# A change to a kernel

A Trainium2 kernel in raw Bass. Each change is traced through the code before it is run; then its result is given, and at the end why.

## The inputs

From the reference program:

~~~python
D_MODEL = 2048
BATCH = 1
SEQ = 256
DEPTH = 1
CHUNK = 64
N_META = 16
LEFT_PAD = CHUNK - N_META
Q_BLOCK = 128
MLA_HEADS = 16
Q_LORA = 512
KV_LORA = 512
QK_NOPE = 128
QK_ROPE = 64
V_HEAD = 128
MLA_WIDTH = MLA_HEADS * V_HEAD
MLA_SCALE = (QK_NOPE + QK_ROPE) ** -0.5
RET_HEADS = 8
RET_DK = 256
RET_DV = 256
RET_WIDTH = RET_HEADS * RET_DV
ROPE_BASE = 10000.0
IN_SIZES = (Q_LORA, KV_LORA, QK_ROPE, RET_HEADS * RET_DK, RET_HEADS * RET_DK, RET_WIDTH, RET_WIDTH, D_MODEL, D_MODEL)
IN_WIDTH = sum(IN_SIZES)
N_GROUPS = 4
EXPERTS_PER_GROUP = 8
N_EXPERTS = N_GROUPS * EXPERTS_PER_GROUP
TOP_K = 2
D_FF_EXPERT = 512
MOE_BLOCK = 128
ALPHA = (2.0 * DEPTH) ** 0.25
BETA = (8.0 * DEPTH) ** -0.25
LN_EPS = 1e-5
kernel_name = 'hybrid_mla_retention_hmoe_deepnorm'
_drawn_inputs = setup_inputs
def setup_inputs(seed: int = 0) -> dict:
    key = jax.random.key(seed)
    ks = jax.random.split(key, 24)
    f32 = jnp.float32
    def nrm(k, shape, scale):
        return jax.random.normal(k, shape, f32) * scale
    return {
        'x': nrm(ks[0], (BATCH, SEQ, D_MODEL), 1.0),
        'meta': nrm(ks[1], (N_META, D_MODEL), 1.0),
        'ln_in_g': 1.0 + nrm(ks[2], (D_MODEL,), 0.02),
        'ln_in_b': nrm(ks[3], (D_MODEL,), 0.02),
        'w_in': nrm(ks[4], (DEPTH, D_MODEL, IN_WIDTH), D_MODEL ** -0.5),
        'w_uq': nrm(ks[5], (DEPTH, Q_LORA, MLA_HEADS * (QK_NOPE + QK_ROPE)), Q_LORA ** -0.5),
        'w_ukv': nrm(ks[6], (DEPTH, KV_LORA, MLA_HEADS * (QK_NOPE + V_HEAD)), KV_LORA ** -0.5),
        'cq_g': 1.0 + nrm(ks[7], (DEPTH, Q_LORA), 0.02),
        'ckv_g': 1.0 + nrm(ks[8], (DEPTH, KV_LORA), 0.02),
        'ret_gn_g': 1.0 + nrm(ks[9], (DEPTH, RET_WIDTH), 0.02),
        'w_pa': nrm(ks[10], (DEPTH, MLA_WIDTH, D_MODEL), BETA * MLA_WIDTH ** -0.5),
        'w_pb': nrm(ks[11], (DEPTH, RET_WIDTH, D_MODEL), BETA * RET_WIDTH ** -0.5),
        'w_out': nrm(ks[12], (DEPTH, D_MODEL, D_MODEL), BETA * D_MODEL ** -0.5),
        'ln1_g': 1.0 + nrm(ks[13], (DEPTH, D_MODEL), 0.02),
        'ln1_b': nrm(ks[14], (DEPTH, D_MODEL), 0.02),
        'w_group': nrm(ks[15], (DEPTH, D_MODEL, N_GROUPS), D_MODEL ** -0.5),
        'b_group': nrm(ks[16], (DEPTH, N_GROUPS), 0.01),
        'w_expert': nrm(ks[17], (DEPTH, D_MODEL, N_EXPERTS), D_MODEL ** -0.5),
        'b_expert': nrm(ks[18], (DEPTH, N_EXPERTS), 0.01),
        'w1': nrm(ks[19], (DEPTH, N_EXPERTS, D_MODEL, D_FF_EXPERT), D_MODEL ** -0.5),
        'w3': nrm(ks[20], (DEPTH, N_EXPERTS, D_MODEL, D_FF_EXPERT), D_MODEL ** -0.5),
        'w2': nrm(ks[21], (DEPTH, N_EXPERTS, D_FF_EXPERT, D_MODEL), BETA * D_FF_EXPERT ** -0.5),
        'ln2_g': 1.0 + nrm(ks[22], (DEPTH, D_MODEL), 0.02),
        'ln2_b': nrm(ks[23], (DEPTH, D_MODEL), 0.02),
    }
def setup_inputs(seed=0):
    import zlib
    import numpy as np
    out = dict(_drawn_inputs(seed))
    spreads = {}
    factors = {'w_uq': 2.671,
     'cq_g': 8.0,
     'ckv_g': 8.0,
     'ret_gn_g': 32.166,
     'b_expert': 16.603,
     'ln2_g': 22.495,
     'ln2_b': 22.981,
     'b_group': 40.806}
    for name, (base, spread) in spreads.items():
        noise = np.random.default_rng([zlib.crc32(name.encode()), seed]).standard_normal(out[name].shape)
        drawn = base * np.exp(spread * noise) if base else spread * noise
        out[name] = __import__('jax').numpy.asarray(drawn.astype(out[name].dtype))
    for name, factor in factors.items():
        out[name] = (out[name] * factor).astype(out[name].dtype)
    return out
~~~

## The kernel

This version passes the check below. Parts that the changes do not touch are left out, as marked.

~~~python
from contextlib import ExitStack
import concourse.bass as bass
from concourse import mybir
F32 = mybir.dt.float32
F32R = mybir.dt.float32r
I32 = mybir.dt.int32
U32 = mybir.dt.uint32
ALU = mybir.AluOpType
ACT = mybir.ActivationFunctionType
AXX = mybir.AxisListType.X
P = 128
D_MODEL = 2048
# ... lines 13 to 38 left out
U = 2048
RING1 = 4
RING2 = 8
HELD = 4
# ... lines 43 to 53 left out
def need(eng, sem, value):
    if not isinstance(value, int) or value > 0:
# ... lines 56 to 68 left out
def moe_trunk(nc, ins, out):
# ... lines 70 to 72 left out
    def place(name, shape, at, dtype=F32):
        size = 4
        for s in shape[1:]:
            size *= s
        assert base + at + size <= end, (name, base + at + size, end)
        return nc.alloc_sbuf_tensor_at(name, shape, dtype, offset=base + at)
    def sem(name):
        return ctx.enter_context(nc.semaphore(name))
    with ctx:
        raw1 = place("raw1", [P, RING1, U], 0)
        wl = place("wl", [P, RING1, U], 0, F32R)
        wh = place("wh", [P, RING1, U], 65536, F32R)
# ... lines 85 to 129 left out
        st = place("st", [P, 2, 3 * P], R0 + 6144)
# ... lines 131 to 214 left out
        s_pv = sem("s_pv")
        s_oa = sem("s_oa")
        s_g = sem("s_g")
        s_m = sem("s_m")
        s_dec = sem("s_dec")
        s_sig = sem("s_sig")
        s_sil = sem("s_sil")
        s_vt = sem("s_vt")
        s_rkr = sem("s_rkr")
        s_rqr = sem("s_rqr")
        s_task = sem("s_task")
        s_vn = sem("s_vn")
        s_std = sem("s_std")
        s_on = sem("s_on")
        s_ob = sem("s_ob")
        s_mt = sem("s_mt")
        s_mth = sem("s_mth")
        s_mtl = sem("s_mtl")
        w_in, w_uq, w_ukv = ins["w_in"][0], ins["w_uq"][0], ins["w_ukv"][0]
        w_pa, w_pb, w_out = ins["w_pa"][0], ins["w_pb"][0], ins["w_out"][0]
        def rows(w, u, c0, width=512):
            return w[512 * u:512 * (u + 1), bass.ds(c0, width)].rearrange("(k p) n -> p k n", p=P)
        def unit_view(t, slot, width=512):
            return t[:, slot, 0:4 * width].rearrange("p (k n) -> p k n", k=4)
        CONSTS = [(lng[:, :], ins["ln_in_g"]), (lnb[:, :], ins["ln_in_b"]), (ones[:, :], ins["ones"])]
        LATE = [(cg[:, 0, :], ins["cq_g"]), (cg[:, 1, :], ins["ckv_g"]), (rot[:, :], ins["rot"]),
                (cos_a[:, :], ins["cos_a"]), (sin_a[:, :], ins["sin_a"]), (cos_b[:, :], ins["cos_b"]),
                (sin_b[:, :], ins["sin_b"]), (gng[:, :], ins["ret_gn_g"])]
        N_CONST, N_LATE = len(CONSTS), len(LATE)
        XR = (10, 22)
        X_SPLIT = [sum(y not in XR for y in range(x)) for x in range(25)]
        PAIRS = N_EXP // 2
        SCRATCH_ROWS = 2 * SEQ
        OUTSIDE = 4 * SCRATCH_ROWS
# ... lines 249 to 254 stand in the diff
        yt = place("yt", [P, KD, SEQ], 115712)
        hx = place("hx", [P, KF, 2 * SLOTS], 163840, F32R)
        hx2 = place("hx2", [P, KF, 2 * SLOTS], 131072, F32R)
        yall = place("yall", [P, D_MODEL], 165888)
        ln1g = place("ln1g", [P, D_MODEL], 191488)
        ln1b = place("ln1b", [P, D_MODEL], 183296)
        wr = place("wr", [P, KD, N_GROUPS + N_EXP], 199680)
        g1t = place("g1t", [P, KD], 201984)
        b1t = place("b1t", [P, KD], 202048)
        lgt = place("lgt", [N_GROUPS + N_EXP, SEQ], 199680)
        gwr = place("gwr", [P, KD, N_GROUPS + N_EXP], 202112)
        wsum = place("wsum", [P, 2, N_GROUPS + N_EXP], 204416)
        wsumb = place("wsumb", [P, 2, N_GROUPS + N_EXP], K0 + 3968)
        lraw = place("lraw", [P, TT, N_GROUPS + N_EXP], K0 + 4256)
        negmu = place("negmu", [P, TT], K0 + 4576)
        yrow = place("yrow", [P, TT, 2, D_MODEL], 32768)
        acc = yrow[:, :, 0, :]
        selt = place("selt", [P, SEQ], 133120)
        identr = place("identr", [P, P], 134144, F32R)
        evens = [place("even_hi", [P, D_MODEL], 174080, F32R), place("even_lo", [P, D_MODEL], 135168, F32R)]
        ln2g = place("ln2g", [P, D_MODEL], 196608)
        ln2b = place("ln2b", [P, D_MODEL], 65536 + 2 * 8192)
        M0 = 183296
        ab = place("ab", [P, 2, FF], M0)
        sg = place("sg", [P, 4 * SLOTS], M0 + 4096)
        hv = place("hv", [P, KF, SLOTS], M0 + 5120)
        zeros = place("zeros", [P, 4 * SLOTS], M0 + 5120)
        pg = place("pg", [P, TT, 2 * SLOTS], M0 + 11712, F32R)
        pd = place("pd", [P, TT, 2, 2 * SLOTS], M0 + 7168)
        wdc = place("wdc", [P, TT, 2, 2], M0 + 9216)
        wd = place("wd", [P, TT, N_EXP, 2], M0 + 9248)
        rk_ = place("rk_", [P, TT, N_EXP + 2], M0 + 9760)
        wt = place("wt", [P, TT, N_EXP], M0 + 10048)
        asg = place("asg", [P, TT, N_EXP], M0 + 10304)
# ... lines 289 to 299 left out
        before = place("before", [P, P], K0 + 3072)
# ... lines 301 to 321 left out
        s_xl1 = sem("s_xl1")
# ... lines 323 to 332 left out
        s_raw2 = [sem(f"s_raw2_{i}") for i in range(RING2)]
        s_wh2 = sem("s_wh2")
        s_wl2 = sem("s_wl2")
# ... lines 336 to 347 left out
        s_gt = sem("s_gt")
        s_xg = sem("s_xg")
        s_yc = sem("s_yc")
        s_yh = sem("s_yh")
        s_ye = [sem(f"s_ye{i}") for i in range(2)]
        s_scat = [sem(f"s_scat{i}") for i in range(2)]
        s_all = sem("s_all")
        s_zt = sem("s_zt")
        s_zs = sem("s_zs")
        s_st = sem("s_st")
        s_stc = sem("s_stc")
        s_own = sem("s_own")
        s_cmb = sem("s_cmb")
        s_yy = sem("s_yy")
        s_y = [sem(f"s_y{i}") for i in range(2 * TT)]
        s_ln2 = sem("s_ln2")
        s_fin = sem("s_fin")
        s_next = sem("s_next")
        s_l2 = sem("s_l2")
        s_acc = sem("s_acc")
        s_ln2b = sem("s_ln2b")
        s_sum = sem("s_sum")
        s_mean = sem("s_mean")
        s_sq2 = sem("s_sq2")
        s_res = sem("s_res")
        w1, w3, w2 = ins["w1"][0], ins["w3"][0], ins["w2"][0]
        def split_units(turn, x):
            return (24 - len(XR)) * (turn + x // 24) + X_SPLIT[x % 24] - 1
        def own_rows(par):
            return slice(SLOTS * par, SLOTS * (par + 1))
        def other_rows(par):
            return slice(SLOTS * (1 - par), SLOTS * (2 - par))
        def whole(turn, x):
            return x % 24 in XR or (isinstance(turn, int) and 24 * turn + x == 0)
        def slot2(x):
# ... lines 383 to 388 stand in the diff
            return [*range(4), *range(4, 20)] if first else [*range(-4, 20)]
        def step(x, first):
            return x if first and x < 4 else x + 4
        G_AT = (4, 6, 8, 10, 16, 18, 20, 22)
        FIRST_BANK = (7, 6, 5, 4, 3, 2, 1, 7)
        G_FIRST = (8, 9, 10, 11, 16, 18, 20, 22)
        LAST_BANK = (0, 1, 6, 7)
        FINAL_BANK = ((2, 3, 4, 5), LAST_BANK)
        routed = []
        def sync_experts(sp):
            def load(turn, x, src):
                n = 24 * turn + x if isinstance(turn, int) else None
                if n is not None and n < RING2:
                    if n < 4:
                        sp.wait_ge(s_ob, 2 * RET_PAIRS + 1)
                    else:
                        sp.wait_ge(s_wused, N_UNITS)
                else:
                    if n == RING2:
                        sp.wait_ge(s_zt, 1)
                        for r in range(SCRATCH_ROWS // P):
                            sp.dma_start(yscr[P * r:P * (r + 1), :].rearrange("p (b c) -> p b c", c=4 * SLOTS),
                                         zeros[:, :].unsqueeze(1).broadcast_to([P, KD // 2, 4 * SLOTS])).then_inc(s_zs, 16)
                        sp.wait_ge(s_h1, TT)
                        sp.wait_ge(s_lg, 1)
                        sp.dma_start(ln2g[:, :], ins["ln2_g"].broadcast_to([P, D_MODEL])).then_inc(s_ln2, 16)
                    done(sp, turn, x - RING2)
                sp.dma_start(unit_view(raw2, slot2(x)) if len(src.shape) == 3 else raw2[:, slot2(x), :],
                             src).then_inc(s_raw2[slot2(x)], 16)
            def up(turn, x, w, e):
                v = w[bass.ds(e, 1), :, :].rearrange("a (p k) n -> p (a k) n", p=P)
                for u in range(4):
                    load(turn, x + u, v[:, 4 * u:4 * u + 4, :])
            def down(turn, x, e):
# ... lines 423 to 436 left out
            def one_round(turn, rounds):
# ... lines 438 to 443 left out
                for t in range(TT):
                    for r in range(2):
                        if isinstance(turn, int):
# ... lines 447 to 475 left out
                pool.dma_start(dst[:, :], src.rearrange("a (k p) -> p (a k)", p=P),
                               allow_slow_non_contiguous=True).then_inc(s_c2, 16)
            nc.gpsimd.iota(tokm[:, :], [[P, TT]], -OUTSIDE, 1,
                           allow_small_or_imprecise_dtypes=True).then_inc(s_tok, 1)
        def pool_experts(pool):
            def scatter(filled, par):
                pool.wait_ge(s_h1, TT)
                pool.wait_ge(s_ye[par], filled)
                pool.indirect_dma_start(yscr[:, :], bass.IndirectOffsetOnAxis(dest[0:SLOTS, par:par + 1], 0),
                                        yall[own_rows(par), :], None, bounds_check=SCRATCH_ROWS - 1,
                                        oob_is_err=False).then_inc(s_scat[par], 16)
            def pairs(first, end):
                with pool.Fori(first, end) as p:
                    scatter(p, 0)
                    scatter(p, 1)
            pool.wait_ge(s_h1, TT)
            nc.gpsimd.memset(zeros[:, :], 0.0).then_inc(s_zt, 1)
            pool.wait_ge(s_zs, 16 * (SCRATCH_ROWS // P))
            def rows_there(rounds):
                for par in range(2):
                    pool.wait_ge(s_scat[par], 16 * PAIRS * rounds - 16)
                if not isinstance(rounds, int):
                    pool.wait_ge(s_used2, 24 * PAIRS * rounds - 4)
                nc.gpsimd.tensor_tensor(marks[:, 5:6], half[:, 0:1], half[:, 0:1], ALU.mult).then_inc(s_all, 1)
            pairs(1, PAIRS)
            pool.wait_ge(s_nx, 1)
            more = pool.value_load(nxi[0:1, 0:1], min_val=0, max_val=ROUNDS - 1)
            rows_there(1)
            with pool.If(more > 0):
                with pool.Fori(0, more) as r:
                    pairs(PAIRS * (r + 1), PAIRS * (r + 2))
                    rows_there(r + 2)
        def scalar_experts(act):
            def hi(turn, x):
# ... lines 510 to 520 stand in the diff
                                     ps[:, bank or 7 - q % 2, :].rearrange("p (k a c) -> p k a c", k=2, a=2),
                                     ACT.Copy).then_inc(s_xg, 1)
            def copy_up(turn, x, j, v):
                done(act, turn, x)
                need(act, s_hm, j)
                nc.scalar.activation(ab[:, v, :], ps[:, v, :], ACT.Copy).then_inc((s_ac, s_bc)[v], 1)
            def sigmoid(j):
                act.wait_ge(s_hm, j + 1)
                nc.scalar.activation(sg[:, :], ps[:, 6, 0:4 * SLOTS], ACT.Sigmoid).then_inc(s_sg, 1)
            def outputs(turn, x, j, par, before_):
                done(act, turn, x)
                need(act, s_scat[par], 16 * before_)
                r = own_rows(par)
                nc.scalar.activation(yall[r, :].rearrange("p (b c) -> p b c", b=4), ps[r, 2:6, :],
                                     ACT.Copy, scale=wsc[r, par:par + 1]).then_inc(s_yc, 1)
            def last_outputs(turn):
                for c in range(2):
                    b = LAST_BANK[2 * c]
                    if c == 0:
                        done(act, turn, 23)
                        need(act, s_scat[1], 16 * turn)
                    h = slice(D_MODEL // 2 * c, D_MODEL // 2 * (c + 1))
                    r = own_rows(1)
                    nc.scalar.activation(yall[r, h].rearrange("p (b c) -> p b c", b=2), ps[r, b:b + 2, :],
                                         ACT.Copy, scale=wsc[r, 1:2]).then_inc((s_yh, s_yc)[c], 1)
            def pair(turn, par, first=False, early=None, last=False, rounds=None):
                for x in body(first):
                    k = step(x, first)
                    if k == 11:
# ... lines 550 to 556 stand in the diff
                    if k == 9 and early:
                        early()
                    if k == 0 and not first:
                        sigmoid(2 * turn - 1)
                    if k == 3:
                        copy_up(turn, x, 2 * turn, 0)
                    if k == 7 and not first:
                        outputs(turn, x, 2 * turn - 1, 1, turn - 1)
                    if k == 12 and not early:
                        sigmoid(2 * turn)
                    if k == 15:
                        copy_up(turn, x, 2 * turn + 1, 0)
                    if k == (23 if last else 19):
                        outputs(turn, x, 2 * turn, 0, turn)
                    if k == 20 and last:
                        sigmoid(2 * turn + 1)
                    if k == 10 and last:
                        act.wait_ge(s_st, rounds)
                        nc.scalar.activation(identr[:, :], ident[:, :], ACT.Copy)
                        nc.scalar.activation(selt[:, :], ps[:, 7, 0:SEQ], ACT.Copy, scale=1.0 / ALPHA).then_inc(s_stc, 1)
                    if k in (1, 10) and last:
                        nc.scalar.activation(evens[k == 1][:, :].rearrange("q (p k) -> q k p", k=KD),
                                             (xh1, xl1)[k == 1][:, 1, :, :].bitcast(F32), ACT.Copy).then_inc(s_own, 1)
                    for q in range(8):
                        if k == (G_FIRST if first else G_AT)[q] and not last:
                            gathered(turn + 1, 1 - par, q)
            def one_round(turn, rounds, early=None):
                if not early:
                    for q in range(8):
                        gathered(turn, 0, q)
                    for x in range(HELD):
                        hi(turn, x)
                pair(turn, 0, first=True, early=early)
                pair(turn + 1, 1)
                with act.Fori(1, PAIRS // 2 - 1) as i:
                    pair(turn + 2 * i, 0)
                    pair(turn + 2 * i + 1, 1)
                pair(turn + PAIRS - 2, 0)
                pair(turn + PAIRS - 1, 1, last=True, rounds=rounds)
                last_outputs(turn + PAIRS - 1)
            def weights_exp():
                for n in range(2):
                    act.wait_ge(s_r1, n + 1)
                    dst = eg if n == 0 else ex
                    nc.scalar.activation(dst[:, :, :], dst[:, :, :], ACT.Exp).then_inc(s_r2, 1)
            hi(0, 1)
            for t in range(TT):
# ... lines 604 to 613 stand in the diff
            with act.If(more > 0):
                with act.Fori(0, more) as r:
                    one_round(PAIRS * (r + 1), r + 2)
            act.wait_ge(s_acc, 1)
            nc.scalar.activation(yrow[:, 0, 1, :], acc[:, 0, :], ACT.Identity, accum_out=mv[:, 0, 0:1]).then_inc(s_sum, 1)
            act.wait_ge(s_mean, 1)
            nc.scalar.activation(yrow[:, 0, 1, :], acc[:, 0, :], ACT.Square, bias=negmu[:, 0:1],
                                 accum_out=mv[:, 0, 1:2]).then_inc(s_sq2, 1)
        def vector_experts(dve, own):
            for t in range(TT):
                s = nc.vector.bn_aggr(mv[:, t, :], bst[:, t, :, :].rearrange("p a b -> p (a b)"))
            own.after(s)
            nc.vector.tensor_scalar_add(var[:, 0:2], mv[:, 0:2, 1], EPS).then_inc(s_var, 1)
            own.after(nc.vector.tensor_scalar_mul(negmu[:, :], mv[:, 0:2, 0], -1.0))
            dve.wait_ge(s_c2, 16 * 12)
            dve.wait_ge(s_yt, 4)
            for t in range(TT):
                s = nc.vector.scalar_tensor_tensor(mrg[:, t, :], mrg[:, t, :], negmu[:, t:t + 1], ln1g[:, :],
                                                   ALU.add, ALU.mult)
            own.after(s)
            dve.wait_ge(s_rstd, 2 * RET_PAIRS + 4)
            def stream(t):
                nc.vector.scalar_tensor_tensor(mrg[:, t, :], mrg[:, t, :], rstd[:, t:t + 1], ln1b[:, :], ALU.mult,
                                               ALU.add).then_inc(s_h1, 1)
            def stream_rest(t):
                dve.wait_ge(s_xh1, t + 1)
                nc.vector.tensor_tensor(xl1[:, t, :, :], mrg[:, t, :].rearrange("q (p k) -> q k p", k=KD),
                                        xh1[:, t, :, :].bitcast(F32), ALU.subtract).then_inc(s_xl1, 1)
            def lo(turn, x):
# ... lines 643 to 649 stand in the diff
            def b3(v, n):
                return v.unsqueeze(2).broadcast_to([P, TT, n])
            def first_max(values, n, oh, tmp, top):
                own.after(nc.vector.tensor_reduce(top, values, AXX, ALU.max))
                own.after(nc.vector.tensor_tensor(tmp, values, b3(top, n), ALU.is_ge))
                own.after(nc.vector.scalar_tensor_tensor(tmp, tmp, -64.0, order[:, 0:n].unsqueeze(1).broadcast_to([P, TT, n]),
                                                         ALU.mult, ALU.add))
                own.after(nc.vector.tensor_reduce(top, tmp, AXX, ALU.min))
                own.after(nc.vector.tensor_tensor(oh, tmp, b3(top, n), ALU.is_equal))
            G, E = N_GROUPS, N_EXP
            dve.wait_ge(s_lg, 1)
            for t in range(TT):
                s = nc.vector.scalar_tensor_tensor(lraw[:, t, :], wsumb[:, 0, :], negmu[:, t:t + 1],
                                                   ps[:, 1, (G + E) * t:(G + E) * (t + 1)], ALU.mult, ALU.add)
            own.after(s)
            routed.append(own.count)
            begun = own.count
            for t in range(TT):
                s = nc.vector.scalar_tensor_tensor(lg[:, t, :], lraw[:, t, :], rstd[:, t:t + 1], wsumb[:, 1, :],
                                                   ALU.mult, ALU.add)
            own.after(s)
            gl, el = lg[:, :, 0:G], lg[:, :, G:G + E]
            own.after(nc.vector.tensor_tensor(r1[:, :, 0:G], gl, brt[:, 0:G].unsqueeze(1).broadcast_to([P, TT, G]), ALU.add))
            first_max(r1[:, :, 0:G], G, ohg[:, :, :], r2[:, :, 0:G], rs[:, 0:2])
            own.after(nc.vector.tensor_scalar(gmask[:, :, :], ohg[:, :, :], -1.0, 1e30, ALU.add, ALU.mult))
            own.after(nc.vector.tensor_tensor(r1[:, :, :], el, brt[:, G:G + E].unsqueeze(1).broadcast_to([P, TT, E]), ALU.add))
            r14 = r1[:, :, :].rearrange("p t (g e) -> p t g e", g=G)
            own.after(nc.vector.tensor_tensor(r14, r14, gmask[:, :, :].unsqueeze(3).broadcast_to([P, TT, G, PER_GROUP]), ALU.add))
            first_max(r1[:, :, :], E, oh1[:, :, :], r2[:, :, :], rs[:, 8:10])
            own.after(nc.vector.scalar_tensor_tensor(r1[:, :, :], oh1[:, :, :], -4e30, r1[:, :, :], ALU.mult, ALU.add))
            first_max(r1[:, :, :], E, oh2[:, :, :], r2[:, :, :], rs[:, 8:10])
            routed.extend(range(begun + 1, own.count))
            nc.vector.tensor_tensor(asg[:, :, :], oh1[:, :, :], oh2[:, :, :], ALU.add).then_inc(s_asg, 1)
            dve.wait_ge(s_asg, 1)
# ... lines 684 to 699 left out
            for x in range(HELD):
# ... lines 701 to 781 left out
            def pair(turn, p, first=False, early=None, last=False):
                for x in body(first):
# ... lines 784 to 791 left out
                    if k == 13 and early:
                        hidden(2 * turn, 0, turn)
                    lo(turn, x + HELD)
                    if k in (3, 10) and early:
                        early[k == 10]()
# ... lines 797 to 802 left out
                    if k == 12 and not early:
# ... lines 804 to 806 left out
            def one_round(turn, rounds, early=None):
                if not early:
                    gather_matrix(turn, 0)
                    for x in range(HELD):
                        lo(turn, x)
                pair(turn, 0, first=True, early=early)
                if early:
# ... lines 814 to 821 left out
                return more if early else None
            more = one_round(0, 1, early=(exponents, combine_weights))
# ... lines 824 to 870 left out
        def tensor_experts(pe, turn_stream, logits):
            for j in range(4):
                turn_stream(j)
            def keep_warm(count, bank=4):
                for _ in range(count):
                    nc.tensor.matmul(ps[:, bank, 0:P], ones[:, :], ident[:, :], start=True, stop=True, skip_group_check=True)
# ... lines 877 to 890 left out
            nc.tensor.matmul(ps[:, 7, 0:N_EXP], ones[:, :], asg[:, 0, :], start=True, stop=False)
            nc.tensor.matmul(ps[:, 7, 0:N_EXP], before[:, :], asg[:, 1, :], start=False, stop=True).then_inc(s_rank, 1)
            def gather(g, q, *waits):
                pe.wait_ge(s_pg, g + 1)
                for s, v in waits:
                    need(pe, s, v)
                need(pe, s_xg, 8 * g + max(q - 1, 0))
                bank = ps[:, 7 - q % 2, :].rearrange("p (k a h s) -> p k a h s", k=2, a=2, h=2)
                for b in range(2):
                    for h, src in enumerate((xh1, xl1)):
                        for t in range(TT):
                            m = nc.tensor.matmul(bank[:, b, :, h, :], src[:, t, 2 * q + b, :],
                                                 pg[:, t, :].rearrange("p (a s) -> p a s", a=2),
                                                 start=t == 0, stop=t == 1, skip_group_check=True)
                m.then_inc(s_gt, 1)
            def first_gather(q, h, tiles_):
                bank = ps[:, FIRST_BANK[q], :].rearrange("p (k a h s) -> p k a h s", k=2, a=2, h=2)
                for b in range(2):
                    for t in tiles_:
                        m = nc.tensor.matmul(bank[:, b, :, h, :], (xh1, xl1)[h][:, t, 2 * q + b, :],
                                             pg[:, t, :].rearrange("p (a s) -> p a s", a=2),
                                             start=t == 0, stop=t == 1, skip_group_check=True)
                if h and tiles_[-1] == TT - 1:
                    m.then_inc(s_gt, 1)
            def unit(turn, x, pairs_, start, stop):
                raw = whole(turn, x)
                if raw:
                    pe.wait_ge(s_raw2[slot2(x)], landed2(turn, x))
                else:
                    pe.wait_ge(s_wl2, split_units(turn, x) + 1)
                one = len({id(a[0]) for a in pairs_}) == 1
                for i, (o, s, c) in enumerate(pairs_):
                    st, sp_ = (start and (i == 0 or not one)), (stop and (i == 3 or not one))
                    if raw:
# ... lines 925 to 931 stand in the diff
            def up(turn, x, u, v, par, a):
                o = ps[:, v, :]
                unit(turn, x, [(o, xg[:, par, 4 * u + k, a, :], 512 * k) for k in range(4)], u == 0, u == 3)
            def down(turn, x, c, banks=(2, 3, 4, 5), of=hx):
                unit(turn, x, [(ps[:, banks[nb], :], of[:, c, :], 512 * nb) for nb in range(4)], c == 0, c == 3)
            def mix(turn, j, a, *waits):
                pe.wait_ge(s_ac, j + 1)
                pe.wait_ge(s_bc, j + 1)
                pe.wait_ge(s_pd, turn + 1)
                for s, v in waits:
                    need(pe, s, v)
                for v in range(2):
                    for f in range(KF):
                        c = SLOTS * (4 * v + f)
                        nc.tensor.matmul(ps[:, 6, c:c + SLOTS], ab[:, v, P * f:P * (f + 1)], fold[:, :],
                                         start=True, stop=True, skip_group_check=True)
                for t in range(TT):
                    m = nc.tensor.matmul(ps[:, 7, 0:2], pd[:, t, a, :], wdc[:, t, a, :], start=t == 0, stop=t == 1,
                                         skip_group_check=True)
                m.then_inc(s_hm, 1)
            def pair(turn, par, first=False, early=False, last=False, rounds=None):
                for x in body(first):
                    k = step(x, first)
                    j = 2 * turn
                    if early and k < 4:
                        pe.wait_ge(s_xg, 2 * k + 2)
                    elif k == 0:
                        pe.wait_ge(s_xg, 8 * turn + 8)
                    if k == 0:
                        need(pe, s_ac, j)
                    if early and k == 8:
                        pe.wait_ge(s_mxr, 1)
                        nc.tensor.transpose(ps[0:1, 5, 0:P], rs[:, 18:19], ident[:, :]).then_inc(s_mxt, 1)
                    if k == 16 and early:
# ... lines 966 to 989 left out
                    if early and k == 0:
                        for q in range(2, 7):
                            first_gather(q, 1, (1,))
                    if early and k == 1:
# ... lines 994 to 998 left out
                    if k == (14 if early else 12):
# ... lines 1000 to 1013 left out
            def stream_back(t):
                for c in range(4):
                    for h, src in enumerate((xh1, xl1)):
                        nc.tensor.matmul(ps[:, FINAL_BANK[t][c], :], identr[:, :],
                                         evens[h][:, 512 * c:512 * (c + 1)] if t else
                                         src[:, t, :, 32 * c:32 * (c + 1)].rearrange("q k p -> q p k"),
                                         start=h == 0, stop=False, skip_group_check=True)
            def last_pair_back(t):
                for c in range(4):
                    nc.tensor.matmul(ps[:, FINAL_BANK[t][c], :], selt[:, P * t:P * (t + 1)], yall[:, 512 * c:512 * (c + 1)],
                                     start=False, stop=True, skip_group_check=True).then_inc(s_cmb, 1)
            def one_round(turn, rounds, early=False):
                if not early:
                    for q in range(8):
                        gather(turn, q)
                pair(turn, 0, first=True, early=early)
# ... lines 1030 to 1052 left out
            for t in range(TT):
                keep_warm(8 if t else 3, 0)
                pe.wait_ge(s_xl1, t + 1)
                for q in range(2 if t else 7):
                    first_gather(q, 1, (t,))
            one_round(0, 1, early=True)
# ... lines 1059 to 1070 left out
        def _(sp):
            def load(n, turn, dst, src):
                need(sp, s_wused, n - RING1 + 1 + 4 * turn if n >= RING1 or not isinstance(turn, int) or turn else 0)
# ... lines 1074 to 1095 left out
            for g in range(MLA_PAIRS):
# ... lines 1097 to 1101 left out
                for to, at, width in ((0, 0, head), (head + ROPE, head, NOPE), (head, head + NOPE, ROPE)):
                    sp.dma_start(dst[:, :, to:to + width], src[:, :, at:at + width]).then_inc(s_raw[n % RING1], 16)
# ... lines 1104 to 1126 left out
        def _(act):
            def hi(n, turn=0):
                landed = 16 * (n // RING1 + 1 + turn + more_loads(n))
                act.wait_ge(s_raw[n % RING1], landed)
                need(act, s_wused, n - RING1 + 1 + 4 * turn if n >= RING1 else 0)
                c = 4 * unit_width(n)
                nc.scalar.activation(wh[:, n % RING1, 0:c], raw1[:, n % RING1, 0:c], ACT.Copy).then_inc(s_wh, 1)
# ... lines 1134 to 1138 left out
            def latents(j, last):
# ... lines 1140 to 1142 left out
                nc.scalar.activation(clat[:, j, :, c:LT], ps[:, b:b + 4, c:LT], ACT.Copy)
# ... lines 1144 to 1148 left out
            def latent_hi(j, count):
                act.wait_ge(s_cn, KR * count)
                c = LAT_C0[j]
                nc.scalar.activation((cqh, ckh)[j][:, :, c:LT], csq[:, j, :, c:LT], ACT.Copy).then_inc(s_ch, 1)
            def key_copy(g):
                act.wait_ge(s_wused, N_KV + g + 1)
                b = 4 * (g % 2)
                nc.scalar.activation(kn[:, 2 * g:2 * g + 2, :], ps[:, b:b + 2, 0:LT], ACT.Copy).then_inc(s_kc, 1)
            def query_copy(g):
                act.wait_ge(s_wused, N_Q + g + 1)
                b = 2 * (g % 4)
                nc.scalar.activation(qro[:, 2 * g + 1, :], ps[:, b + 1, 0:SEQ], ACT.Copy).then_inc(s_qc, 1)
                nc.scalar.activation(qn[:, 2 * g:2 * g + 2, :], ps[:, b, :].rearrange("p (a q) -> p a q", a=2),
                                     ACT.Copy).then_inc(s_qc, 1)
# ... lines 1163 to 1170 left out
            def transposed(h):
                act.wait_ge(s_pt, h + 1)
                need(act, s_pv, h - 1)
                nc.scalar.activation(pt[:, h % 2, :], ps[:, 4 + h % 2, 0:3 * P], ACT.Copy)
                nc.scalar.activation(ptm[0:2 * N_META, h % 2, :], ps[0:2 * N_META, 6 + h % 2, SEQ:2 * SEQ],
                                     ACT.Copy).then_inc(s_ptc, 1)
# ... lines 1177 to 1187 left out
            nc.scalar.activation(grow[:, :], ps[0:2 * KD, 7, 0:P], ACT.Copy).then_inc(s_gc0, 1)
            for c in range(2):
# ... lines 1190 to 1192 left out
                nc.scalar.activation(wh[:, 0, U // 2 * c:U // 2 * (c + 1)], raw1[:, 0, U // 2 * c:U // 2 * (c + 1)],
                                     ACT.Copy).then_inc((s_wh0, s_wh)[c], 1)
# ... lines 1195 to 1197 left out
            hi(1)
            affine(4)
            affine(5)
            hi(2)
            affine(6)
            affine(7)
            for n in range(N_GA):
# ... lines 1205 to 1210 left out
                if n == N_KV:
                    act.wait_ge(s_wused, N_KR + 1)
                    nc.scalar.activation(krt[:, :], ps[:, 4, 0:LT], ACT.Copy).then_inc(s_krc, 1)
# ... lines 1214 to 1218 left out
                if n:
                    hi(n + 2)
# ... lines 1221 to 1227 left out
            for i in range(H_MLA + 2):
                if i == 0:
                    query_copy(MLA_PAIRS - 1)
                hi(N_GA + i + 2)
# ... lines 1232 to 1237 left out
            for n in range(N_PA + 2, N_RET):
                hi(n + 2)
            act.wait_ge(s_zero, 1)
            def values(g, x):
                act.wait_ge(s_task, 10 * g + x + 1)
                if x < 2:
                    nc.scalar.activation(vn[:, x, :], ps[:, 6 + x, :], ACT.Copy).then_inc(s_vn, 1)
                else:
                    nc.scalar.activation(vnm[0:N_META, :], ps[0:N_META, 6, :], ACT.Copy).then_inc(s_vn, 1)
# ... lines 1247 to 1249 left out
            def retention(turn, first=False):
                for k in range(16):
                    hi(N_RET + k + 2, 4 * turn)
                    if k == 12:
                        act.wait_ge(s_wused, N_RET + 12 + 16 * turn)
                        act.wait_ge(s_rqr, turn + 1)
                        nc.scalar.activation(vt[:, :, :], ps[:, 2:6, 0:LT], ACT.Copy).then_inc(s_vt, 1)
# ... lines 1257 to 1260 left out
            def gates(turn, first=False):
                for k in range(8):
# ... lines 1263 to 1265 left out
                    hi(N_GB + k + 2, 2 * turn)
# ... lines 1267 to 1276 left out
            for b in range(KD):
                act.wait_ge(s_mt, b + 1)
                nc.scalar.activation(oth[:, b, :], ps[:, b % 8, 0:SEQ], ACT.Copy).then_inc(s_mth, 1)
            def turned(j):
                act.wait_ge(s_yt, j + 1)
                act.wait_ge(s_rd, 4)
                nc.scalar.activation(yt[:, 4 * j:4 * j + 4, :],
                                     ps[:, 2 * j:2 * j + 2, :].rearrange("p b (k q) -> p (b k) q", k=2),
                                     ACT.Copy).then_inc(s_ytc, 1)
            for k in range(14):
                hi(N_OUT + k + 2)
# ... lines 1288 to 1290 left out
            nc.scalar.activation(lgt[:, :], ps[0:N_GROUPS + N_EXP, 0, 0:SEQ], ACT.Copy).then_inc(s_lgc, 1)
            scalar_experts(act)
        @block.vector
        def _(dve):
# ... lines 1295 to 1327 left out
            for c in range(2):
# ... lines 1329 to 1331 left out
                h = slice(U // 2 * c, U // 2 * (c + 1))
# ... lines 1333 to 1486 left out
            def scores(g, x):
                dve.wait_ge(s_task, 10 * g + 4 + x)
                if x < 2:
                    d = decay[:, bass.ds(2 * g + x, 1), :].squeeze(1)
                    b = 7 - x
                    nc.vector.tensor_tensor(st[:, x, 0:2 * P], ps[:, b, 0:2 * P], d, ALU.mult)
                    nc.vector.tensor_tensor(st[:, x, 2 * P:3 * P], ps[:, b, 2 * P:3 * P], d[:, 0:P],
# ... lines 1494 to 1648 left out
        def _(pe):
            def t_unit(n, turn, u, banks, c0=0, width=LT, ready=None, turned=None):
# ... lines 1651 to 1654 left out
                for k in range(4):
# ... lines 1656 to 1659 left out
                    for b, (bank, col, opens) in enumerate(banks):
                        c = 512 * k + P * b
                        for j, (w, s) in enumerate(((wh, hth), (wh, htl), (wl, hth))):
                            m = nc.tensor.matmul(ps[:, bank, col:col + width], w[:, n % RING1, c:c + P],
                                                 s[:, 4 * u + k, c0:c0 + width],
                                                 start=opens and u == 0 and k == 0 and j == 0,
                                                 stop=u == 3 and k == 3 and j == 2, skip_group_check=True)
# ... lines 1667 to 1670 left out
            def n_unit(n, turn, u, bank, srcs, c0, between=None):
                sh, sl = srcs
                need(pe, s_wl, n + 1 + 4 * turn)
                for k in range(4):
                    if k and between:
                        between(4 * u + k - 1)
                    for t in range(TT):
                        c = c0 + P * t
                        for j, (s, w) in enumerate(((sh, wh), (sh, wl), (sl, wh))):
                            m = nc.tensor.matmul(ps[:, bank + t, :], s[:, 4 * u + k, c:c + P],
                                                 w[:, n % RING1, 512 * k:512 * (k + 1)],
                                                 start=u == 0 and k == 0 and j == 0,
                                                 stop=u == 3 and k == 3 and j == 2, skip_group_check=True)
# ... lines 1684 to 1701 left out
            for _ in range(20):
                nc.tensor.matmul(ps[:, 6, 0:P], ident[:, :], ident[:, :], start=True, stop=True, skip_group_check=True)
# ... lines 1704 to 1711 left out
            for _ in range(8):
                nc.tensor.matmul(ps[:, 6, 0:P], ident[:, :], ident[:, :], start=True, stop=True, skip_group_check=True)
# ... lines 1714 to 1743 left out
            def values(g):
# ... lines 1745 to 1749 left out
                for col, c, opens in ((0, X0, True), (2 * VH, X1, False)):
                    for k in range(4):
                        for j, (s, w) in enumerate(((ckh, w4[0]), (ckh, w4[1]), (ckl, w4[0]))):
                            nc.tensor.matmul(ps[:, bank, col:col + 2 * VH], s[:, k, c:c + P],
                                             w[:, k, :, NOPE:NOPE + VH],
                                             start=opens and k == 0 and j == 0, stop=k == 3 and j == 2,
                                             skip_group_check=True)
                if g == 0:
                    pe.wait_ge(s_ckm, 1)
                for k in range(4):
                    for j, w in enumerate(w4):
                        m = nc.tensor.matmul(ps[0:2 * N_META, bank + 1, 0:2 * VH], ckm[:, k, :],
                                             w[:, k, :, NOPE:NOPE + VH], start=k == 0 and j == 0,
                                             stop=k == 3 and j == 1, skip_group_check=True)
                m.then_inc(s_wused, 1)
            def queries(g):
# ... lines 1766 to 1773 left out
                for b, col, opens, part in ((0, 0, True, 0), (0, SEQ, False, 2), (1, 0, True, 1)):
                    for k in range(4):
                        c = 384 * k + P * part
                        for j, (w, s) in enumerate(((wh, cqh), (wh, cql), (wl, cqh))):
                            m = nc.tensor.matmul(ps[:, bank + b, col:col + SEQ], w[:, n % RING1, c:c + P], s[:, k, X0:LT],
                                                 start=opens and k == 0 and j == 0, stop=k == 3 and j == 2,
                                                 skip_group_check=True)
                m.then_inc(s_wused, 1)
            def rotate(g):
                pe.wait_ge(s_qc, 2 * g + 1)
                nc.tensor.matmul(ps[:, 2 * (g % 4) + 1, SEQ:2 * SEQ], rot[:, :], qro[:, 2 * g + 1, :], start=True,
                                 stop=True, skip_group_check=True).then_inc(s_rotd, 1)
            def attend(h):
# ... lines 1787 to 1790 left out
                for t, (c0, kt) in enumerate(((0, KT0), (KT0, KT1))):
                    q = slice(P * t, P * (t + 1))
                    o = ps[:, 4 + h % 2, c0:c0 + kt]
                    nc.tensor.matmul(o, qn[:, h, q], kn[:, h, 0:kt], start=True, stop=False, skip_group_check=True)
                    m = nc.tensor.matmul(o, qro[:, 2 * g, q], kr[:, a, 0:kt], start=False, stop=True, skip_group_check=True)
# ... lines 1796 to 1808 left out
            def weigh(h):
# ... lines 1810 to 1813 left out
                nc.tensor.matmul(o, vx[:, 0, v], pt[:, h % 2, 0:SEQ], start=True, stop=False, skip_group_check=True)
                nc.tensor.matmul(o, vm[:, v], ptm[:, h % 2, :], start=False, stop=False, skip_group_check=True)
                nc.tensor.matmul(o[:, P:SEQ], vx[:, 1, v], pt[:, h % 2, SEQ:3 * P], start=False, stop=True,
                                 skip_group_check=True).then_inc(s_pv, 1)
# ... lines 1818 to 1884 left out
            def ret_scores(g, a):
# ... lines 1886 to 1891 left out
                for c0, w, q0, key in ((0, SEQ, 0, X0), (SEQ, P, P, X1)):
                    for d in range(2):
                        m = nc.tensor.matmul(ps[:, 7 - a, c0:c0 + w], rk[:, a, d, key:key + P], rq[:, a, d, q0:SEQ],
                                             start=d == 0, stop=d == 1, skip_group_check=True)
                m.then_inc(s_task, 1)
            def ret_meta_scores(g):
                pe.wait_ge(s_std, 3 * g + 1)
                for a in range(2):
                    for d in range(2):
                        m = nc.tensor.matmul(ps[0:N_META, 7, SEQ * a:SEQ * (a + 1)], rk[:, a, d, 0:X0],
                                             rq[:, a, d, :], start=d == 0, stop=d == 1, skip_group_check=True)
                m.then_inc(s_task, 1)
            def retain(g, a):
                pe.wait_ge(s_std, 3 * g + 3)
                v = slice(DK * a, DK * (a + 1))
                for t in range(TT):
                    o = ps[:, 6 + a, DK * t:DK * (t + 1)]
                    nc.tensor.matmul(o, stm[:, a, P * t:P * (t + 1)], vnm[:, v], start=True, stop=False,
                                     skip_group_check=True)
                    m = nc.tensor.matmul(o, st[:, a, P * t:P * (t + 1)], vn[:, 0, v], start=False, stop=t == 0,
                                         skip_group_check=True)
                m = nc.tensor.matmul(o, st[:, a, 2 * P:3 * P], vn[:, 1, v], start=False, stop=True,
                                     skip_group_check=True)
# ... lines 1915 to 1974 left out
            def logits(j):
                pe.wait_ge(s_ytc, j + 1)
                for b in range(4 * j, 4 * j + 4):
                    m = nc.tensor.matmul(ps[0:N_GROUPS + N_EXP, 0, 0:SEQ], gwr[:, b, :], yt[:, b, :],
                                         start=b == 0, stop=b == KD - 1, skip_group_check=True)
                if j == 3:
                    m.then_inc(s_lgt, 1)
            for j in range(4):
# ... lines 1983 to 1985 left out
                for u in range(4):
                    n = N_OUT + 4 * j + u
                    pe.wait_ge(s_wl, n + 1)
                    for k in range(4):
                        for t in range(TT):
                            for s, w in ((oth, wh), (oth, wl), (otl, wh)):
                                m = nc.tensor.matmul(ps[:, bank + t, :], s[:, 4 * u + k, P * t:P * (t + 1)],
                                                     w[:, n % RING1, 512 * k:512 * (k + 1)],
                                                     start=u == 0 and k == 0 and s is oth and w is wh,
                                                     stop=u == 3 and k == 3, skip_group_check=True)
# ... lines 1996 to 2062 left out
~~~

## The check

Each version is built for the chip and then run in the instruction-level simulator with its race detector on. The run must end, and the outputs must be finite and agree with the reference within bounds. A version can fail by a data race, a semaphore race, a deadlock, NaN or inf, wrong values, a read of memory that it has not written, or a refusal by the build. The simulator fills memory that was never written with NaN and refuses most reads of bytes that still belong to an earlier tile. The race detector takes semaphore waits and drains, with what follows from them, as order. Queue order serves between TensorE's matmuls and transposes, except in the row-tile case below; on another engine it does not order a compute instruction's write after an earlier compute instruction's read, whatever the distance. It also counts as data races, when nothing orders them, two engines on one PSUM bank and 32-partition quadrant, reads included; two matmuls from different row tiles of one tiling mode into one bank and quadrant; and two Pool instructions in which different Q7 cores both read or both write the same 16 partitions, the cores being counted from each operand's start partition. A wait on an engine's compute instruction covers its earlier compute instructions. Most reads of SBUF or PSUM bytes last written under another tensor's name are refused, padding included.

## Change 1, to the kernel above

~~~diff
--- before.py
+++ after.py
@@ -249,6 +249,7 @@
         raw2 = place("raw2", [P, RING2, U], 0)
         wl2 = place("wl2", [P, RING2, U], 0, F32R)
         wh2 = place("wh2", [P, HELD, U], 65536, F32R)
+        wh_e = {n: place(f"wh_e{n}", [P, U], at, F32R) for n, at in ((5, 147456), (6, 155648), (7, 165888))}
         xh1 = place("xh1", [P, TT, KD, P], 98304, F32R)
         xl1 = place("xl1", [P, TT, KD, P], 114688, F32R)
         xg = place("xg", [P, 2, KD, 2, 2 * SLOTS], 131072, F32R)
@@ -383,6 +384,10 @@
             return (x + 4) % RING2
         def landed2(turn, x):
             return 16 * (24 // RING2 * turn + (x + 4) // RING2 + (slot2(x) >= 4))
+        def aside(turn, x):
+            return isinstance(turn, int) and 24 * turn + x in wh_e
+        def wh_of(turn, x):
+            return wh_e[x][:, :] if aside(turn, x) else wh2[:, x % HELD, :]
         def done(eng, turn, x):
             eng.wait_ge(s_used2, 24 * turn + x + 1)
         def body(first):
@@ -510,11 +515,13 @@
                 if whole(turn, x):
                     return
                 act.wait_ge(s_raw2[slot2(x)], landed2(turn, x))
-                if isinstance(turn, int) and 24 * turn + x <= HELD:
+                if isinstance(turn, int) and 24 * turn + x < RING2:
                     act.wait_ge(s_wused, N_UNITS)
+                    if 24 * turn + x == 7:
+                        act.wait_ge(s_xl1, 1)
                 else:
                     done(act, turn, x - HELD)
-                nc.scalar.activation(wh2[:, x % HELD, :], raw2[:, slot2(x), :], ACT.Copy).then_inc(s_wh2, 1)
+                nc.scalar.activation(wh_of(turn, x), raw2[:, slot2(x), :], ACT.Copy).then_inc(s_wh2, 1)
             def gathered(g, par, q, bank=None):
                 act.wait_ge(s_gt, 8 * g + q + 1)
                 nc.scalar.activation(xg[:, par, 2 * q:2 * q + 2, :, :],
@@ -550,7 +557,7 @@
                         copy_up(turn, x, 2 * turn, 1)
                     if k == (19 if last else 23):
                         copy_up(turn, x, 2 * turn + 1, 1)
-                    if x + HELD != HELD or not early:
+                    if x + HELD not in (4, 5, 6, 7) or not early:
                         hi(turn, x + HELD)
                     if k == 14 and early:
                         sigmoid(2 * turn)
@@ -604,10 +611,13 @@
                 act.wait_ge(s_h1, t + 1)
                 nc.scalar.activation(xh1[:, t, :, :], mrg[:, t, :].rearrange("q (p k) -> q k p", k=KD),
                                      ACT.Copy).then_inc(s_xh1, 1)
-            for x in (2, 3, 4):
+            for x in (2, 3, 4, 5):
                 hi(0, x)
             for q in range(8):
                 gathered(0, 0, q, FIRST_BANK[q])
+                if q == 1:
+                    for x in (6, 7):
+                        hi(0, x)
             one_round(0, 1, early=weights_exp)
             act.wait_ge(s_nx, 1)
             more = act.value_load(nxi[0:1, 0:1], min_val=0, max_val=ROUNDS - 1)
@@ -643,7 +653,7 @@
                 if whole(turn, x):
                     return
                 dve.wait_ge(s_wh2, split_units(turn, x) + 1)
-                nc.vector.tensor_tensor(wl2[:, slot2(x), :], raw2[:, slot2(x), :], wh2[:, x % HELD, :].bitcast(F32),
+                nc.vector.tensor_tensor(wl2[:, slot2(x), :], raw2[:, slot2(x), :], wh_of(turn, x).bitcast(F32),
                                         ALU.subtract).then_inc(s_wl2, 1)
             for t in range(TT):
                 stream(t)
@@ -925,7 +935,7 @@
                         m = nc.tensor.matmul(o, s.bitcast(F32), raw2[:, slot2(x), c:c + 512], start=st, stop=sp_,
                                              skip_group_check=True)
                     else:
-                        nc.tensor.matmul(o, s, wh2[:, x % HELD, c:c + 512], start=st, stop=False, skip_group_check=True)
+                        nc.tensor.matmul(o, s, wh_of(turn, x)[:, c:c + 512], start=st, stop=False, skip_group_check=True)
                         m = nc.tensor.matmul(o, s, wl2[:, slot2(x), c:c + 512], start=False, stop=sp_,
                                              skip_group_check=True)
                 m.then_inc(s_used2, 1)
~~~

### Trace

**Step 1. Hunks in order.**
- 249: `wh_e` adds three F32R tensors [128, 2048] of 8192 bytes each: unit 5 at 147456, unit 6 at 155648, unit 7 at 165888.
- 383: `aside` and `wh_of` choose `wh_e[x]` when turn is the integer 0 and x is 5, 6 or 7, otherwise `wh2[:, x % HELD, :]`.
- 510: `hi` waits `s_wused` for n below 8 (was n <= 4), adds `s_xl1` >= 1 for n = 7, and writes `wh_of`.
- 550: the early pair skips `hi` for units 4 to 7 (was unit 4 only).
- 604: ACT now does units 2 to 5 before the first gather copies, and 6 and 7 after copy q = 1.
- 643, 925: `lo` on DVE and `unit` on TensorE read `wh_of`.

**Step 2. What shares the new bytes?** `own_rows` spans two halves of 128 partitions, so SLOTS is 64. `xg` is [P, 2, 16, 2, 128] floats: 32768 bytes, 131072 to 163840. Half `par` = 0 ends at 147456 and half `par` = 1 is 147456 to 163840. Units 5 and 6 therefore sit exactly on `xg[:, 1]`. `hx` takes 163840 to 165888. `yall` takes 165888 to 174080, exactly unit 7. `even_hi` starts at 174080, clear. No space grows: the addresses lie inside ranges already placed.

**Step 3. Do the counts of `s_wh2` still match?** ACT runs `hi(0,1)`, then 2, 3, 4, 5, then 6, 7, then 8 from the early pair at x = 4. The order ascends with no gap. `lo(0,5)` waits `split_units(0,5) + 1` = (5 - 1) + 1 = 5, and unit 5 is the fifth increment. Unit 7 waits 7, unit 8 waits 8. Unit 0 is whole and skipped everywhere. Counts agree.

**Step 4. Raw data and old `wh2` slots.** `slot2(5)` = 1, `landed2(0,5)` = 16 * (0 + 1 + 0) = 16, and `load` sends n = 5 to that slot. Slots 2 and 3 likewise serve 6 and 7. `hi(0,8)` takes the else branch and waits `done(act, 0, 4)`, so `wh2` slot 0 is free. `hi(0,9)` writes slot 1, last used by unit 1, and waits for unit 5. In later turns `24 * turn + x` is 20 or more, so `aside` is false. In the repeated rounds turn is not an integer and `early` is None, so `hi` runs for 4 to 7 as before.

**Step 5. Can the earlier `hi` calls deadlock the first gathers?** Units 6 and 7 come after `gathered(0, 0, 1, ...)`, which needs `s_gt` >= 2. `first_gather` increments `s_gt` only for h = 1 and the last t, and TensorE waits `s_xl1` >= t + 1 before that. So `s_xl1` is already 2 when unit 7 asks for 1. No cycle is seen here.

**Step 6. Unit 7 against `yall`.** The first `yall` write in the early pair is `outputs` at k = 19, x = 15, behind `done(act, 0, 15)`, that is `s_used2` >= 16. Unit 7 on TensorE is finished by count 8, and it had waited `s_wl2`, so DVE's `lo(0,7)` read is finished too. `outputs` rewrites rows 0 to 63 under `yall`'s own name before the scatter reads those rows. The earlier owner of these bytes stands in left-out lines; `s_wused` at N_UNITS and `s_xl1` are the waits offered, and no conflict is visible in print.

**Step 7. Unit 6 against `xg[:, 1]`.** `gathered(1, 1, q)` writes `xg[:, 1, 2*q:2*q+2]`, 2 * 2 * 128 * 4 = 2048 bytes at 147456 + 2048q. Unit 6 is covered by q = 4 to 7. `G_FIRST` puts these at k = 16, 18, 20, 22, so x = 12 and up. `hi(0, 16)` at x = 12 has waited `done(act, 0, 12)` first. Unit 6 is long finished.

**Step 8. Unit 5 against `xg[:, 1]`.** Copies q = 0 to 3 cover it, at k = 8, 9, 10, 11. In the first body k = x + 4 from x = 4, so these are x = 4, 5, 6, 7. By hand on ACT:
- x = 4, k = 8: `hi(0, 8)` waits `s_used2` >= 5, so units 0 to 4 are finished. Then `gathered(1, 1, 0)` waits `s_gt` >= 9 and writes bytes 147456 to 149504, which are columns 0 to 511 of `wh_e5`.
- x = 5, k = 9: `hi(0, 9)` waits `s_used2` >= 6, then q = 1 writes columns 512 to 1023. Ordered after unit 5.
- x = 6 and 7: counts 7 and 8, ordered.

So q = 1, 2, 3 close and q = 0 does not close through `s_used2`: count 5 excludes unit 5, which reads `wh_of(0, 5)[:, c:c + 512]` with c = 0 first.

**Step 9. Could `s_gt` >= 9 cover unit 5?** It would if TensorE issued `gather(1, 0)` after unit 5. The loop lines that place the later gathers are left out. What prints: `G_FIRST` is defined outside the engine functions, and ACT consumes q = 0 at k = 8, when TensorE has just ended unit 4. `gather` itself waits `s_pg` >= 2 and `s_xg` >= 8; neither depends on unit 5 by any printed line. The gather must precede unit 9 because `hi(0, 9)` follows `gathered(1, 1, 0)` on ACT, so units 5 to 8 remain possible places but only the paired step k = 8 fits the schedule naturally. With the gather at k = 8, its semaphore covers TensorE work up to that gather and not the following unit 5.

ACT then writes `xg` while TensorE reads `wh_e5`, two engines on the same SBUF bytes with nothing between them. The Trainium skill's overview page says engines run in parallel and synchronise only through semaphores, and calls unsynchronised access a real hazard.

Before the change unit 5 lived in `wh2` slot 1, outside `xg`, so the early q = 0 copy needed no such wait.

**Step 10. How would it show?** TensorE reads columns 0 to 511 at the start of unit 5, while ACT must first see the gather's semaphore. The values may well come out right. The race detector, taking only waits and drains, with what follows from them, as order between two engines, would report the missing edge. In the reversed order TensorE would read bytes written under `xg`'s name, with no wait between the two either; that is less likely in time.

**Step 11. Operands.** F32R activation output, the bitcast to F32 in `lo`, and a [128, 512] moving slice match the former forms. All start at partition 0. Legal.

**Step 12. Forecast.** Counts, slots, units 6 and 7 and the deadlock question close. The remaining fault is ACT's `gathered(1, 1, 0)` over `wh_e5` columns 0 to 511, held only by `s_used2` >= 5 and a gather that probably precedes unit 5. The left-out placement of that gather keeps some chance of a pass. A data race is the expected first failure.

Verdict before the run: it fails with a data race (chance of passing: 27 in 100).

### Result

The version failed with a data race.

~~~text
RaceCondition: Single-core race (core 0)
WRITE(xg_131) without proper synchronization with prior op READ(wh_e5_126) which is PE instruction #6476, but this WRITE is only synchronized with PE instructions through #6475.
Prior Instruction I-11728 :  PE Matmult wait:S[s_wl2]>=5 out=[dt.float32@ps_set+512:[[4096, 128], [1, 512]]] in=[dt.float32r@wh_e5_126_set:[[2048, 128], [1, 512]], dt.float32r@xg_131_set+1024:[[8192, 128], [1, 128]]] start_tensor_calc=False stop_tensor_calc=False tile_size=(128, 128) tile_position=(0, 0) 
Current Instruction I-2206 : ACT Activation wait:S[s_gt]>=9 out=[dt.float32r@xg_131_set+4096:[[8192, 128], [1, 512]]] in=[dt.float32@ps_set+3584:[[4096, 128], [1, 512]], 0, 1, 0] func=ActivationFunctionType.Copy  update:S[s_xg]++1
~~~

## Trying a fix

Step 8 found it: ACT's q = 0 copy (`xg` offset 4096, 512 columns) covers the head of `wh_e5`, which PE #6476 reads, while `s_gt` >= 9 reaches only #6475. A repair needs `s_used2` >= 6 before that copy; waiting there keeps `wh_e5` and the early order.

~~~diff
--- before.py
+++ after.py
@@ -587,4 +587,6 @@
                     for q in range(8):
                         if k == (G_FIRST if first else G_AT)[q] and not last:
+                            if early and q == 0:
+                                done(act, turn, 5)
                             gathered(turn + 1, 1 - par, q)
             def one_round(turn, rounds, early=None):
~~~

`done(act, turn, 5)` waits `s_used2` >= 6, the end of unit 5, which itself waited for DVE's `lo(0, 5)`. Copies q = 1 to 3 follow on ACT, and unit 6's bytes start at q = 4. Unit 5 needs only `s_wl2` >= 5, raised before this point, and `gather(1, 1)` asks for only `s_xg` >= 8, so no deadlock appears in print. A left-out PE wait before unit 5, or a later conflict, is the remaining risk. Chance of passing: 88 in 100.

The patched version passed the check.

The pass confirms that the race is gone and that the earlier wait causes no deadlock; the patched version was not run on a chip. The patch cures the fault, giving up the overlap of copy q = 0 with unit 5. "A repair needs `s_used2` >= 6": other bytes for unit 5 would serve too. "asks for only `s_xg` >= 8": `gather` also waits `s_pg` >= 2. "raised before this point": no printed ACT wait shows it.

## Why change 1 failed

The deciding rule, from the message and the Trainium skill's overview page, is that engines are ordered only by semaphores. A wait for the unit before, or for the gather that feeds the copy, is no wait for unit 5. In the earlier kernel unit 5 lay in `wh2` slot 1, outside `xg`. A chip is exposed too: if unit 5 starts late, it reads gathered tokens as weights; not run.

The trace in hindsight. Steps 8 and 9 decided it, with the right cause. Step 8 is false in one place: "x = 6 and 7: counts 7 and 8". `XR` holds 10, so `hi(0, 10)` returns at `if whole(turn, x)` before any wait; at x = 6 it adds no count of 7. Copy q = 2 is still ordered after unit 5 by the count of 6 from `hi(0, 9)`.

Step 9 placed the gather by a guess, its loop lines being left out; the message settles that it comes before unit 5's first matmul. Step 6 left the earlier owner of the `yall` bytes open, in left-out lines. The patched version keeps unit 7 there behind `s_xl1` >= 1, and its pass finds no fault in that.

To carry over. When a weight buffer is moved onto a half of a double buffer, check for each piece of that half's next fill that its write is ordered, by its own wait or by an earlier one, after the last access to the bytes it overwrites. A wait for the unit before, or for a gather issued before that access, does not cover it.
